# A change to a kernel

A Trainium2 kernel in raw Bass. Each change is traced through the code before it is run; then its result is given, and at the end why.

## The inputs

From the reference program:

~~~python
D_MODEL = 1024
BATCH = 1
SEQ = 512
DEPTH = 2
DEC_BATCH = 8
DEC_SEQ = 1
PAST_LEN = 1024
PAGE_SIZE = 128
ROPE_THETA = 10000.0
LN_EPS = 1e-5
NEG_INF = -1e30
ALPHA = (2 * DEPTH) ** 0.25
BETA = (8 * DEPTH) ** -0.25
N_EVEN = (DEPTH + 1) // 2
N_ODD = DEPTH // 2
WINDOW = 128
SWA_HEADS = 8
SWA_KV_HEADS = 2
SWA_HEAD_DIM = 64
SWA_GROUP = SWA_HEADS // SWA_KV_HEADS
RET_HEADS = 8
RET_DK = 64
RET_DV = 64
RET_CHUNK = 128
SWA_Q_W = SWA_HEADS * SWA_HEAD_DIM
SWA_KV_W = SWA_KV_HEADS * SWA_HEAD_DIM
RET_QK_W = RET_HEADS * RET_DK
RET_V_W = RET_HEADS * RET_DV
EVEN_SPLITS = (SWA_Q_W, SWA_KV_W, SWA_KV_W, RET_QK_W, RET_QK_W, RET_V_W, RET_V_W)
EVEN_IN_W = SWA_Q_W + 2 * SWA_KV_W + 2 * RET_QK_W + 2 * RET_V_W
EVEN_OUT_W = SWA_Q_W + RET_V_W
MLA_HEADS = 8
MLA_Q_RANK = 256
MLA_KV_RANK = 128
MLA_NOPE = 64
MLA_ROPE = 32
MLA_V = 64
MLA_IN_W = MLA_Q_RANK + MLA_KV_RANK + MLA_ROPE
MLA_ROW_W = MLA_KV_RANK + MLA_ROPE
Q_BLOCK = 128
N_MEM = 256
MEM_HEADS = 4
MOE_TOP_K = 2
~~~

The reference program's inputs, by name, type and shape:

~~~text
x_prompt: float32 [1, 512, 1024]
x_sample: float32 [8, 1, 1024]
mem_prompt: float32 [1, 256, 1024]
cache_swa_k: float32 [1, 8, 128, 2, 64]
cache_swa_v: float32 [1, 8, 128, 2, 64]
state_ret: float32 [1, 8, 8, 64, 64]
cache_mla: float32 [1, 80, 128, 160]
page_table: int32 [8, 8]
cache_mem_k: float32 [2, 8, 256, 4, 64]
cache_mem_v: float32 [2, 8, 256, 4, 64]
w_in_even: float32 [1, 1024, 2816]
swa_sink: float32 [1, 8]
ret_gn_g: float32 [1, 512]
ret_gn_b: float32 [1, 512]
w_out_even: float32 [1, 1024, 1024]
w_in_odd: float32 [1, 1024, 416]
mla_q_norm: float32 [1, 256]
mla_kv_norm: float32 [1, 128]
w_uq: float32 [1, 256, 768]
w_uk: float32 [1, 128, 8, 64]
w_uv: float32 [1, 128, 8, 64]
w_out_odd: float32 [1, 512, 1024]
w_mem_q: float32 [2, 1024, 256]
w_mem_k: float32 [2, 1024, 256]
w_mem_v: float32 [2, 1024, 256]
w_mem_o: float32 [2, 256, 1024]
moe_w_group: float32 [2, 1024, 4]
moe_b_group: float32 [2, 4]
moe_w_router: float32 [2, 1024, 16]
moe_b_router: float32 [2, 16]
moe_w_in: float32 [2, 16, 1024, 512]
moe_w_out: float32 [2, 16, 256, 1024]
ln_g: float32 [2, 3, 1024]
ln_b: float32 [2, 3, 1024]
~~~

## The kernel

This version passes the check below. Parts that the changes do not touch are left out, as marked.

~~~python
from contextlib import ExitStack
import numpy as np
import concourse.bass as bass
from concourse import mybir
F32 = mybir.dt.float32
I32 = mybir.dt.int32
U32 = mybir.dt.uint32
ALU = mybir.AluOpType
ACT = mybir.ActivationFunctionType
AX = mybir.AxisListType
P = 128
D = 1024
KD = D // P
SEQ = 512
DB = 8
T = SEQ + DB
HALF = T // 2
NT = 5
ROWS = [128, 128, 128, 128, 8]
PAST = 1024
DEPTH = 2
ALPHA = (2 * DEPTH) ** 0.25
# ... lines 23 to 28 left out
SLOTS = 5
ARENA = 21300
PIECE = 2048
EXTRA_SLOTS = 4
# ... lines 33 to 38 stand in the diff
def tile_cols(t):
    return slice(t * P, t * P + ROWS[t])
def shape_constants():
    f = np.float32
# ... lines 43 to 81 left out
    small[:, LIMITS:LIMITS + STEPS] = CAP * np.arange(1, STEPS + 1)
# ... lines 83 to 87 left out
    before = np.arange(NE)[None, :] < np.arange(NE)[:, None]
    route[:, 2:4] = before.reshape(1, 2, P)
    return {
        "c_ident": np.eye(P, dtype=f),
# ... lines 92 to 177 left out
def decoder_step(nc, io, outs):
# ... lines 179 to 183 left out
    W = []
# ... lines 185 to 221 left out
    for n, (name, src, shape, last) in enumerate(W):
        slots = range(SLOTS + EXTRA_SLOTS if name[0] in ("wi", "wo") else SLOTS)
        slot = min(slots, key=lambda q: J[W[held[q][-1]][3]] if q in held else -1)
        before = held.setdefault(slot, [])
# ... lines 226 to 229 left out
    with ExitStack() as ctx:
        def sb(name, shape, dt=F32):
            return ctx.enter_context(nc.sbuf_tensor(name, shape, dt))
        def sem(name):
            return ctx.enter_context(nc.semaphore(name))
        PS = ctx.enter_context(nc.psum_tensor("PS", [P, 4, 1024], F32))
        ring = sb("ring", [P, SLOTS, PIECE])
        x = sb("x", [P, NT, D])
        xT = sb("xT", [P, KD, T])
        oT = xT
        ident = sb("ident", [P, P])
# ... lines 241 to 247 left out
        lnc = sb("lnc", [P, 3 * DEPTH, 2, KD])
# ... lines 249 to 270 left out
        rms = sb("rms", [P, 2, 4])
# ... lines 272 to 297 left out
        S = part(4, 64)
# ... lines 299 to 325 left out
        xsT = part(2, KD, CAP)
        ex = part(2, 2, CAP)
        actT = part(2, 2, CAP)
# ... lines 329 to 347 left out
        hot_place = part(2 * NT, CAP)
# ... lines 349 to 367 left out
        kvg = part(P)
        qg = part(2)
# ... lines 370 to 374 left out
        krp = part(16, P, at0=qn_at)
        srow = [part(1032, at0=0), part(1032, at0=qr_at - 512)]
        pTn = part(2, P, at0=1032)
        ctx_row = part(2, P, at0=1288)
# ... lines 379 to 395 stand in the diff
        spill_s = [{n: sem(f"spill{l}_{n}") for n in ("weights_in", "xs_in", "pe", "act", "dve", "y_out")} for l in range(DEPTH)]
        n_stored = [0]
        def pair(key):
            return PS[:, J[key] % 4, :]
        def full(eng, key):
            n = J[key]
            eng.wait_ge(pair_full[n % 4], n // 4 + 1)
        def free(ins, key):
            ins.then_inc(pair_free[J[key] % 4], 1)
        def taken(eng, key):
            n = J[key]
            eng.wait_ge(pair_free[n % 4], n // 4 + 1)
        def wview(name):
            n = WI[name]
            shape, slot = W[n][2], PLACE[n][0]
            size = int(np.prod(shape))
            at_ = ARENA - (SLOTS + EXTRA_SLOTS - slot) * PIECE
            v = ring[:, slot, 0:size] if slot < SLOTS else arena[:, at_:at_ + size]
# ... lines 414 to 437 left out
        SCALE = {"swa": 0.125, "mem0": 0.125, "mem1": 0.125, "mla": 96.0 ** -0.5}
        block = ctx.enter_context(nc.Block())
        @block.sync
# ... lines 441 to 450 stand in the diff
                name, src, shape, last = W[n]
                slot, use, before = PLACE[n]
                if before is not None:
                    full(sp, W[before][3])
                if slot >= SLOTS:
                    sp.wait_ge(s["x_ready"], NT * 3 * name[1] + 1)
                sp.dma_start(wview(name), src).then_inc(slot_landed[slot], 16)
            def spilled_weights(l, n):
                sem_ = spill_s[l]
                with spilled(sp, l):
                    for slot in range(3):
                        full(sp, W[max(m for m in range(n) if PLACE[m][0] == slot)][3])
                    for j in range(SPILL):
                        if j:
                            sp.wait_ge(sem_["pe"], 3 * j)
                        e = sp.value_load(spill[0:1, 1 + j:2 + j], min_val=0, max_val=NE - 1)
                        sp.dma_start(ring[:, 0:2, :].rearrange("p a (k n) -> p (a k) n", n=512),
                                     io["moe_w_in"][l, bass.ds(e, 1)].rearrange("o (k p) n -> p (o k) n", p=P)
                                     ).then_inc(sem_["weights_in"], 16)
                        sp.dma_start(ring[:, 2, :].rearrange("p (k n) -> p k n", k=2),
                                     io["moe_w_out"][l, bass.ds(e, 1)].rearrange("o (k p) n -> p (o k) n", p=P)
                                     ).then_inc(sem_["weights_in"], 16)
                    sp.wait_ge(sem_["pe"], 3 * SPILL)
            pages_before = WI[("out", 1, 0)]
            for n in range(len(W)):
                if W[n][0] == ("uk",):
                    spilled_weights(0, n)
                if n == pages_before:
                    sp.wait_ge(s["ptab_in"], 16)
                    sp.wait_ge(s["moe_done"], 1)
                    for b in range(DB):
                        for pg in range(NPAGE):
                            i = b * NPAGE + pg
                            r = sp.value_load(ptab[0:1, i:i + 1], min_val=0, max_val=79)
                            page = io["cache_mla"][0, bass.ds(r, 1)].rearrange("o p r -> p (o r)")
                            sp.dma_start(nat[:, i, :], page[:, 0:P]).then_inc(s["pages_in"], 16)
                            sp.dma_start(natr[:, 32 * i:32 * i + 32], page[:, P:ROW_W]).then_inc(s["pages_in"], 16)
# ... lines 488 to 490 left out
        def _(pool):
            step = [0]
            def load(dst, src, signal):
                pool.dma_start(dst, src).then_inc(s[signal], 16)
            def store(dst, src):
                pool.dma_start(dst, src).then_inc(s["stored"], 16)
                n_stored[0] += 1
            def load_ln(i):
                load(lnb[:, 0, :], io["ln_g"][i // 3, i % 3].partition_broadcast(P), "ln_in")
                load(lnb[:, 1, :], io["ln_b"][i // 3, i % 3].partition_broadcast(P), "ln_in")
            n_rstd = [0]
            def power(v):
                n_rstd[0] += 1
                pool.wait_ge(s["var_ready"], n_rstd[0])
                pool.tensor_tensor(v, v, small[0:v.shape[0], 36:36 + v.shape[1]], ALU.pow).then_inc(s["rstd_ready"], 1)
# ... lines 506 to 508 left out
            def gains(i, t):
                if t == 0:
                    pool.wait_ge(s["ln_in"], 32 * (i + 1))
                    if i % 3 == 1:
                        pool.wait_ge(s["x_out"], 16 * NT * (i // 3 + 1))
# ... lines 514 to 519 left out
            def dispatch(l):
                for t in range(NT):
                    pool.wait_ge(s["ln_norm"], NT * (3 * l + 1) + t + 1)
                    pool.dma_start(x_rows[t * P:t * P + ROWS[t], :], x[0:ROWS[t], t, :]).then_inc(s["x_out"], 16)
                pool.wait_ge(s["x_out"], 16 * NT * (l + 1))
# ... lines 525 to 566 left out
            load(lnc[:, :, :, :], io["ln_by_feature"], "lnc_in")
            pool.dma_start(y_rows.rearrange("(s b) d -> s b d", b=NB)[:, NE:, :], io["c_no_row"].to_broadcast([CAP, SPILL, D])
                           ).then_inc(s["no_rows"], 16)
            load(ptab[:, :], io["page_table"].rearrange("(o b) g -> o (b g)", o=1), "ptab_in")
            for l in range(DEPTH):
# ... lines 572 to 577 left out
            load(gng[:, 0, :], io["ret_gn_g"][0].partition_broadcast(P), "gn_in")
            load(gng[:, 1, :], io["ret_gn_b"][0].partition_broadcast(P), "gn_in")
            full(pool, ("mkT", 1))
            for dst, name in ((Kw, "cache_swa_k"), (Vw, "cache_swa_v")):
                load(dst[0:127, :, :], io[name][0, :, 1:128].rearrange("b s h d -> s b (h d)"), "cache_in")
            taken(pool, ("va",))
            taken(pool, ("kaTok",))
            for b in range(DB):
                load(Kw[127:128, b, :], sRs[b:b + 1, :], "newk_in")
                load(Vw[127:128, b, :], v_tok[b:b + 1, 4, 0:128], "newk_in")
            store(swa_k_p[0, 0].rearrange("s h d -> s (h d)"), ka_tok[:, :])
            store(swa_v_p[0, 0].rearrange("s h d -> s (h d)"), v_tok[:, 3, 0:128])
            pool.wait_ge(s["cache_in"], 32)
            pool.wait_ge(s["newk_in"], 16 * 16)
            for src, dst in ((Kw, swa_k_s), (Vw, swa_v_s)):
                store(dst[0].rearrange("b s h d -> s b (h d)"), src[:, :, :])
            full(pool, ("swO",))
            for par in range(2):
                for b in range(DB):
                    load(Ss[par * 64:par * 64 + 64, b, :, :],
                         io["state_ret"][0, b].rearrange("(j t) k e -> t k j e", t=2)[par], "state_in")
            pool.wait_ge(s["rope_done"], 14)
            pool.wait_ge(s["const_in"], 16 * 7)
            for n in range(1, 4):
                if n > 1:
                    full(pool, ("retO", n - 1))
                pool.tensor_tensor(qd, qrT[:, :, tile_cols(n)], qdec[:, :, :], ALU.mult).then_inc(s["qd_ready"], 1)
                power(st[:, 16:24])
            power(st[:, 16:24])
            pool.wait_ge(s["qd_ready"], 3)
            load(route[:, :, :], io["c_route"], "route_in")
# ... lines 609 to 615 left out
            power(rstd[0:ROWS[0], 0, 0:1])
            power(rstd[0:ROWS[1], 1, 0:1])
            power(st[0:8, 16:24])
            for t in range(2, NT):
                power(rstd[0:ROWS[t], t % 2, 0:1])
            pool.wait_ge(s["gated_ready"], 5)
            full(pool, ("y", 0, 4))
# ... lines 623 to 633 stand in the diff
                    full(pool, ("pkT", 1))
                    load_ln(3)
                    pool.wait_ge(s["stored"], 16 * n_stored[0])
                    powers(3 * l)
                else:
                    pool.wait_ge(s["states_out"], 16 * 2 * (DB + 1))
                for b in range(DB):
                    for dst, name, sg in ((Kc, "cache_mem_k", "kc_in"), (Vc, "cache_mem_v", "vc_in")):
                        load(dst[:, b, :, :], io[name][l, b].rearrange("(c p) h d -> p c (h d)", p=P), sg)
                for t in range(NT):
                    gains(3 * l, t)
                pool.wait_ge(s["x_ready"], NT * (3 * l + 1))
                load_ln(3 * l + 1)
                powers(3 * l + 1)
# ... lines 648 to 655 stand in the diff
                r = ROWS[t]
                pool.wait_ge(s["ln_norm"], NT * 5 + t + 1)
                pool.tensor_tensor(x[0:r, t, :], x[0:r, t, :], lnb[0:r, 1, :], ALU.add).then_inc(s["x_ready"], 1)
                pool.wait_ge(s["x_ready"], NT * 5 + t + 1)
                dst = y_prompt[0, t * P:t * P + P] if t < 4 else y_sample.rearrange("b s d -> (b s) d")
                store(dst, x[0:ROWS[t], t, :])
            pool.wait_ge(s["stored"], 16 * n_stored[0])
        @block.tensor
        def _(pe):
# ... lines 665 to 670 left out
                mm.then_inc(pair_full[J[key] % 4], 1)
            def transpose_x(i, more=None):
                for t in range(NT):
# ... lines 674 to 680 stand in the diff
                    if more:
                        more(t)
            def by_feature(key, lhs, rhs, nk, out_rows=slice(0, P), start=True, last=True):
                o = pair(key)
                for k in range(nk):
# ... lines 686 to 689 left out
            def attention(kind, score, apply, between=lambda n: None):
# ... lines 691 to 696 left out
                def step_t(i):
# ... lines 698 to 702 left out
                    for c in range(w // P):
                        for h in range(g):
                            col = (c * g + h) * P
                            mm = pe.transpose(o[:, col:col + P], b[:, h, c * P:c * P + P], ident[:, :])
# ... lines 707 to 721 left out
            pe.wait_ge(s["ident_in"], 16)
            transpose_x(-1)
            mem_tok = arena[:, 2048:4096].rearrange("p (a b) -> p a b", a=2)
            pe.wait_ge(s["mem_loaded"], 16)
            for m in range(2):
                key = ("memT", m)
                o = open_(key)
                for k in range(KD):
                    mm = pe.transpose(o[:, k * P:k * P + P], mem_tok[:, m, k * P:k * P + P], ident[:, :])
                close(mm, key)
            taken(pe, ("memT", 1))
            for l in range(DEPTH):
# ... lines 734 to 768 left out
            def chunks(what, i, j):
# ... lines 770 to 812 left out
            pe.wait_ge(s["cache_in"], 32)
# ... lines 814 to 965 left out
            def cross_attention(l):
# ... lines 967 to 990 left out
                pe.wait_ge(s["q_wide_ready"], l + 1)
                scores = pair(("msS", l))
                for key in (("kcT", l, 0), ("kcT", l, 1), ("msS", l), ("kcT", l, 2), ("kcT", l, 3), None):
                    if key is not None and key[0] == "kcT":
                        g = key[2]
                        o = open_(key)
                        for bb in range(2):
                            for hc in range(2):
                                for c in range(2):
                                    col = bb * 512 + hc * 256 + c * P
# ... lines 1001 to 1024 left out
                for bank in range(2):
                    for c in range(2):
                        col = (2 * bank + c) * P
                        mm = pe.transpose(o[:, col:col + P], sRm[:, bank, c * P:c * P + P], ident[:, :])
# ... lines 1029 to 1043 left out
            def router_logits(l):
                key = ("rt", l)
                def tile(t):
                    taken(pe, ("xT", 3 * l + 1, t))
                    for k in range(KD):
                        mm = pe.matmul(pair(key)[0:ROWS[t], t * 32:t * 32 + 20], xT[:, k, tile_cols(t)], wr[:, l, k, :],
                                       start=(k == 0), stop=(k == KD - 1))
                    return mm
                def after(t):
                    if t == 0:
                        return
                    if t == 1:
                        open_(key)
                        pe.wait_ge(s["router_in"], 16 * 8)
# ... lines 1058 to 1062 left out
            def experts(l):
# ... lines 1064 to 1073 left out
                pe.wait_ge(s["places_ready"], l + 1)
                for n in range(2 * NT):
                    r = ROWS[n % NT]
                    mm = pe.matmul(o[0:CAP, 0:NB], hot_place[0:r, n, :], hot_block[0:r, n, :], start=(n == 0), stop=(n == 2 * NT - 1))
                close(mm, key)
                def rows_to_features(o, src):
                    for k in range(KD):
                        col = 512 * (k // 4) + CAP * (k % 4)
                        mm = pe.transpose(o[:, col:col + CAP], src[0:CAP, k * P:k * P + P], ident[0:CAP, 0:CAP])
                    return mm
                def hidden(o, w, xT_):
                    for c in range(4):
                        col = 512 * (c // 2) + CAP * (c % 2)
                        for k in range(KD):
                            mm = pe.matmul(o[:, col:col + CAP], w(k)[:, c * P:c * P + P], xT_[:, k, :], start=(k == 0), stop=(k == KD - 1))
                    return mm
                def output(o, w, a):
                    for h in range(2):
                        for c in range(2):
                            mm = pe.matmul(o[0:CAP, 512 * h:512 * h + 512], a[:, c, :], w[:, c, 512 * h:512 * h + 512],
# ... lines 1094 to 1133 left out
            def latent_attention():
                taken(pe, ("xT", 2, 4))
# ... lines 1136 to 1138 left out
                for c in range(4):
                    mm = pe.transpose(o[:, c * P:c * P + P], wview(("uk",))[:, c * P:c * P + P], ident[:, :])
                close(mm, key)
                def oin_back(t):
# ... lines 1143 to 1145 left out
                    pe.wait_ge(s["oin_ready"], t + 1)
# ... lines 1147 to 1176 left out
                def q_rope_back(t):
                    key = ("qrT", t)
                    o = open_(key)
                    pe.wait_ge(s["qrtok_ready"], t + 1)
# ... lines 1181 to 1240 left out
                def page_scores(b):
# ... lines 1242 to 1246 left out
                    for h in range(2):
                        pe.matmul(o[:, 512 * h:512 * h + 512], qlS[:, b, :], ckvp[:, b % 2, 512 * h:512 * h + 512],
                                  start=True, stop=False, skip_group_check=True, **wide(r0))
                        for pg in range(4):
                            col = 512 * h + pg * P
# ... lines 1252 to 1278 left out
                def outputs_back():
# ... lines 1280 to 1282 left out
                    for i in range(2):
                        mm = pe.transpose(o[:, i * P:i * P + P], ctx_row[:, i, :], ident[:, :])
# ... lines 1285 to 1291 left out
                for j in range(4):
                    key = ("uv", j)
                    open_(key)
                    for q in range(2):
                        h = 2 * j + q
                        mm = by_feature(key, lambda k: wview(("uv",))[:, 64 * h:64 * h + 64], lambda k: ctxT[:, h, :], 1,
                                        out_rows=slice(64 * q, 64 * q + 64))
# ... lines 1299 to 1311 left out
        CHUNKS = [(("qa", j), qaT[:, j, :]) for j in range(4)] + [(("ka", j), kaD[:, j, :]) for j in range(2)]
# ... lines 1313 to 1328 left out
        @block.scalar
        def _(act):
            def copy(dst, src):
                return act.activation(dst, src, ACT.Copy)
# ... lines 1333 to 1340 stand in the diff
                for t in range(NT):
                    r = ROWS[t]
# ... lines 1343 to 1349 stand in the diff
            for m in range(2):
                take(("memT", m), memT[:, :, m * P:m * P + P], lambda o: o.rearrange("p (k q) -> p k q", k=KD))
            for l in range(DEPTH):
                if l:
                    act.wait_ge(s["mk_stored"], 1)
                for m in range(2):
# ... lines 1356 to 1358 left out
                    free(copy(mv[:, l, m, :], pair(key)[:, 512:768]), key)
                take(("mkT", l), mkT[:, l, :, :], lambda o: o[:, 0:512].rearrange("p (c q) -> p c q", c=2))
            def swap(i):
# ... lines 1362 to 1365 left out
                for q in range(4):
                    a, b = 32 * q, 32 * (q ^ 1)
                    ins = copy(halves(swapb[a:a + 32, i % 2, :]), halves(pair(key)[b:b + 32, :]))
                ins.then_inc(s["swapped"], 1)
# ... lines 1370 to 1374 left out
            free(copy(v_tok[0:8, 4, 0:P], pair(key)[0:8, 512:640]), key)
            def take_projected(key):
# ... lines 1377 to 1380 left out
                elif key[0] == "vr":
                    i = key[1]
                    if key[2] == 0:
                        take(key, v_tok[:, 0:4, P + 256 * i:P + 256 * i + 256], lambda o: o.rearrange("p (t n) -> p t n", t=4))
                    else:
                        take(key, v_tok[0:8, 4, P + 256 * i:P + 256 * i + 256], lambda o: o[0:8, 0:256])
# ... lines 1387 to 1396 left out
            free(copy(sRs[0:8, :], pair(key)[0:8, P:2 * P]), key)
            take_projected(("qr", 0))
            def attention(kind, between=lambda n: None):
                base = A0[kind]
                blocks = BLOCKS[kind]
                def exps(i):
# ... lines 1403 to 1407 left out
                    for h in range(g):
                        ins = act.activation(prob_view(kind, i)[:, h, :], score_view(kind, i)[:, h, :], ACT.Exp,
# ... lines 1410 to 1443 left out
            for key in SWA_SAMPLE:
                if key[0] in ("vr", "g"):
                    take_projected(key)
                elif key == ("kwT",):
                    take(key, pbuf[:, 0, :], lambda o: o)
                elif key == ("swS",):
                    take(key, sTs.rearrange("p (b k h) -> p k b h", b=8, k=2),
                         lambda o: o.rearrange("p (k n) -> p k n", k=2)[:, :, 0:32].rearrange("p k (b h) -> p k b h", b=8))
                elif key == ("swT",):
                    row_exps(sRs, 64, P, 0.125, True)
                    take(key, pTs_sw, lambda o: o[:, 0:64])
                elif key == ("swO",):
                    take(key, o_swa_s, lambda o: o[:, 0:32].rearrange("p (c b) -> p c b", c=4))
            def take_gated(n):
                r = ROWS[n]
                take(("retG", n), oT[:, 4:8, tile_cols(n)], lambda o: o[:, 0:4 * r].rearrange("p (c q) -> p c q", c=4))
# ... lines 1460 to 1462 left out
            free(act.activation(ks_tok[0:8, :], pair(("skT",))[0:8, 0:512], ACT.Copy, scale=0.125), ("skT",))
            take_gated(3)
            take(("sO",), soT, lambda o: o[:, 0:32].rearrange("p (c b) -> p c b", c=4))
            taken(act, ("sU", 3))
            for par in range(2):
                for b in range(DB):
                    act.dma_start(ret_s[0, b].rearrange("(j t) k e -> t k j e", t=2)[par],
                                  Ss[par * 64:par * 64 + 64, b, :, :]).then_inc(s["states_out"], 16)
                act.dma_start(ret_p[0, 0].rearrange("(j t) k e -> t k j e", t=2)[par], S[par * 64:par * 64 + 64, :, :]
                              ).then_inc(s["states_out"], 16)
            take_gated(4)
            def cross_attention(l):
                for j in range(2):
                    take(("mq", l, j), halves(qmT[:, j, :]), halves)
                act.wait_ge(s["states_out"], 16 * 2 * (DB + 1))
                attention(f"mem{l}")
                act.wait_ge(s["q_wide_zero"], l + 1)
                for h in range(4):
                    q = 64 * (h % 2)
                    ins = copy(q_wide[q:q + 64, h // 2, :, h], qmT[q:q + 64, h // 2, 512:520])
                ins.then_inc(s["q_wide_ready"], 1)
                for g in range(4):
                    take(("kcT", l, g), KcT[:, g % 2, :, :, :], lambda o: o.rearrange("p (a b c) -> p a b c", a=2, b=2))
# ... lines 1486 to 1488 left out
                for i in range(2):
                    ins = act.activation(sRm[:, i, :], pair(key)[:, 512 * i:512 * i + 256], ACT.Exp, bias=st[:, 26 + i:27 + i],
                                         scale=0.125, accum_out=st[:, 28 + i:29 + i])
                free(ins, key)
                take(("msT", l), pTm, lambda o: o[:, 0:512].rearrange("p (i c r) -> p i c r", i=2, c=2))
                take(("msO", l), oT[:, 0:2, 512:520], lambda o: o[:, 0:16].rearrange("p (c b) -> p c b", c=2))
            def experts(l):
                for n in range(2):
                    act.wait_ge(s["router_neg"], 2 * l + n + 1)
                    v = (rA, rs[:, 5:6, :])[n]
                    act.activation(v, v, ACT.Exp).then_inc(s["router_exp"], 1)
                def features(o):
                    return lambda k: o[:, 512 * (k // 4) + CAP * (k % 4):512 * (k // 4) + CAP * (k % 4) + CAP]
                def step_x(e):
                    key = ("moeX", l, e)
                    full(act, key)
                    if e >= 2:
                        full(act, ("moeH", l, e - 2))
                    free(gained(lambda k: xsT[:, e % 2, k, :], features(pair(key)), 3 * l + 1), key)
                def step_h(e):
# ... lines 1509 to 1512 left out
                    act.activation(ex[:, e % 2, :, :], pair(key)[:, 0:2 * CAP].rearrange("p (c q) -> p c q", c=2), ACT.Exp, scale=-1.0
                                   ).then_inc(s["moe_exp"], 1)
                def step_y(e):
# ... lines 1516 to 1518 left out
                    take(key, ybuf[0:CAP, e % 2, :], lambda o: o[0:CAP, :])
                    taken(act, key)
                    act.dma_start(y_rows.rearrange("(s b) d -> s b d", b=NB)[:, e, :], ybuf[0:CAP, e % 2, :]).then_inc(y_out[e % 2], 16)
# ... lines 1522 to 1525 left out
                with spilled(act, l):
                    act.wait_ge(y_out[0], 16 * uses(NE, 2, l, NE - 2))
                    for j in range(SPILL):
                        act.wait_ge(sem_["pe"], 3 * j + 1)
                        gained(lambda k: xsT[:, 0, k, :], features(PS[:, 0, :]), 3 * l + 1).then_inc(sem_["act"], 1)
                        act.wait_ge(sem_["pe"], 3 * j + 2)
                        act.activation(ex[:, 0, :, :], PS[:, 1, 0:2 * CAP].rearrange("p (c q) -> p c q", c=2), ACT.Exp, scale=-1.0
# ... lines 1533 to 1536 left out
                        copy(ybuf[0:CAP, 0, :], PS[0:CAP, 2, :]).then_inc(sem_["act"], 1)
                        act.wait_ge(sem_["act"], 3 * j + 3)
                        act.dma_start(y_rows.rearrange("(s b) d -> s b d", b=NB)[:, NE + j, :], ybuf[0:CAP, 0, :]
                                      ).then_inc(sem_["y_out"], 16)
                for t in range(NT):
                    r = ROWS[t]
                    act.wait_ge(y_in[t], 32 * (l + 1))
                    v = y_of[0:r, 0, t, :]
                    act.activation(v, v, ACT.Copy, scale=rs[0:r, 8, t:t + 1]).then_inc(s["y_scaled"], 1)
            def latent_attention():
                take(("ukT",), ukT, lambda o: o[:, 0:512].rearrange("p (c q) -> p c q", c=4))
                act.wait_ge(s["odd_in"], 32)
                def back(t):
# ... lines 1550 to 1552 left out
                    r = ROWS[t]
                    for c in range(2):
                        act.activation(cqT[:, c, tile_cols(t)], o[:, c * P:c * P + r], ACT.Copy, scale=qg[:, c:c + 1])
                    copy(ckvT[:, tile_cols(t)], o[:, 2 * P:2 * P + r])
                    free(copy(krT4[:, tile_cols(t)], o[:, 3 * P:3 * P + r]), key)
                for t in range(NT):
# ... lines 1559 to 1561 left out
                    if t:
                        act.wait_ge(s["sq_done"], t)
                    act.activation(scratch[0:r, 0:256], pair(key)[0:r, 0:256], ACT.Square, accum_out=rms[0:r, t % 2, 0:1])
                    act.activation(scratch[0:r, 256:384], pair(key)[0:r, 256:384], ACT.Square,
                                   accum_out=rms[0:r, t % 2, 1:2]).then_inc(s["sq_done"], 1)
# ... lines 1567 to 1577 left out
                act.wait_ge(s["qrS_zero"], 1)
                copy(qlS[:, :, 0:8], q_lat[:, :, 512:520].rearrange("p h b -> p b h"))
                full(act, ("qrT", 4))
                for q in range(4):
                    ins = copy(qrS[32 * q:32 * q + 32, q, :, 0:8], pair(("qrT", 4))[32 * q:32 * q + 32, 0:64].rearrange("p (h b) -> p b h", h=8))
# ... lines 1583 to 1606 left out
                for i in range(2):
                    ins = copy(ctxT[:, :, 512 + 4 * i:516 + 4 * i].rearrange("p h b -> p b h"),
# ... lines 1609 to 1612 left out
            act.wait_ge(s["lnc_in"], 16)
# ... lines 1614 to 1624 left out
        def _(dve):
            steps = [0]
            def link(ins):
                ins.then_inc(s["vec_step"], 1)
                steps[0] += 1
                dve.wait_ge(s["vec_step"], steps[0])
            dve.wait_ge(s["const_in"], 16 * 7)
            def rotate_chunk(i):
                key, dst = CHUNKS[i]
# ... lines 1634 to 1638 left out
                dve.tensor_tensor(dst, dst, swapb[:, i % 2, :], ALU.add).then_inc(s["rope_done"], 1)
# ... lines 1640 to 1651 left out
            def attention(kind, between=lambda n: None):
# ... lines 1653 to 1674 left out
                def scale(i):
# ... lines 1676 to 1682 left out
                    for h in range(g):
                        v = prob_view(kind, i)[:, h, :]
                        ins = dve.tensor_scalar(v, v, rowsum[:, m, h:h + 1], None, ALU.mult)
                    ins.then_inc(s["probs_ready"], 1)
# ... lines 1687 to 1708 left out
            def memory_rows_softmax(l):
# ... lines 1710 to 1715 left out
                for i in range(2):
                    ins = dve.tensor_scalar(sRm[:, i, :], sRm[:, i, :], st[:, 30 + i:31 + i], None, ALU.mult)
                ins.then_inc(s["row_probs"], 1)
            dve.wait_ge(s["sink_in"], 32)
# ... lines 1720 to 1725 left out
            def variance(ins):
                ins.then_inc(s["var_ready"], 1)
# ... lines 1728 to 1736 left out
            def new_state(n):
# ... lines 1738 to 1747 left out
                free(dve.tensor_tensor(S[64:P, :, :], u[64:P, :, 64:P], S[64:P, :, :], ALU.add), key)
            def gated(n):
                key = ("retO", n) if n < 4 else ("sOt",)
                r = ROWS[n]
# ... lines 1752 to 1767 left out
                free(dve.tensor_tensor(by_bank, o, mean_b.unsqueeze(3).to_broadcast([r, 2, 4, 64]), ALU.subtract), key)
# ... lines 1769 to 1776 left out
            dve.wait_ge(s["gn_in"], 32)
# ... lines 1778 to 1786 left out
            def new_sample_state(j):
# ... lines 1788 to 1790 left out
                for q in (0, 64):
                    ins = dve.scalar_tensor_tensor(Ss[q:q + 64, :, j, :], Ss[q:q + 64, :, j, :], small[q:q + 64, 12 + j:13 + j],
                                                   u[q:q + 64, :, q:q + 64], ALU.mult, ALU.add)
                free(ins, key)
            def norm(i):
                def stats(t):
                    r = ROWS[t]
                    xt = x[0:r, t, :]
# ... lines 1799 to 1805 stand in the diff
                        free(dve.scalar_tensor_tensor(xt, xt, ALPHA, pair(key)[0:r, :], ALU.mult, ALU.add), key)
                        taken(dve, key)
                    else:
                        n = NT * (i // 3) + t + 1
                        dve.wait_ge(s["y_scaled"], n)
                        y1, y2 = (y_of[0:r, c, t, :] for c in range(2))
                        link(dve.scalar_tensor_tensor(y1, y2, rs[0:r, 9, t:t + 1], y1, ALU.mult, ALU.add))
                        dve.scalar_tensor_tensor(xt, xt, ALPHA, y1, ALU.mult, ALU.add).then_inc(s["combined"], 1)
                        dve.wait_ge(s["combined"], n)
# ... lines 1815 to 1818 left out
                def normalise(t, n):
                    r = ROWS[t]
                    xt = x[0:r, t, :]
                    dve.wait_ge(s["rstd_ready"], n)
                    ins = dve.tensor_scalar(xt, xt, mv_t[0:r, t % 2, 0:1], rstd[0:r, t % 2, 0:1], ALU.subtract, ALU.mult)
                    if i == 3 * DEPTH - 1:
                        link(ins)
# ... lines 1826 to 1831 stand in the diff
                n = stats(0)
                if i == 0:
                    for j in range(2, 4):
                        new_sample_state(j)
                for t in range(NT):
                    more = stats(t + 1) if t + 1 < NT else None
                    normalise(t, n)
# ... lines 1839 to 1844 stand in the diff
                link(dve.tensor_tensor(tmp, v, mb, ALU.is_equal))
                link(dve.tensor_tensor(tmp, tmp, io4, ALU.mult))
                link(dve.tensor_reduce(rs[:, 11, :], tmp, AX.X, ALU.min))
                link(dve.tensor_tensor(out, rs[:, 11, :].unsqueeze(2).to_broadcast([P, NT, 4]), io4, ALU.is_equal))
            def router(l):
# ... lines 1850 to 1854 left out
                free(dve.tensor_tensor(L[0:8, 4, :], o[0:8, 4, 0:20], rb[0:8, l, :], ALU.add), key)
# ... lines 1856 to 1893 left out
                free(dve.tensor_copy(so_far[:, 0, :], ranks[:, 0, :]), key)
# ... lines 1895 to 1941 left out
            def experts(l):
# ... lines 1943 to 1956 left out
                def link_spilled(ins):
                    ins.then_inc(sem_["dve"], 1)
# ... lines 1959 to 1967 left out
            def latent_attention():
                dve.wait_ge(s["odd_in"], 32)
                dve.memset(qlS, 0.0)
                dve.memset(qrS, 0.0).then_inc(s["qrS_zero"], 1)
                for t in range(NT):
# ... lines 1973 to 1979 left out
                    dve.wait_ge(s["sq_done"], t + 1)
# ... lines 1981 to 1989 left out
                    dve.tensor_copy(kr4[0:r, t % 2, :].rearrange("p (a b) -> p a b", a=4),
                                    kr.unsqueeze(1).to_broadcast([r, 4, 32])).then_inc(s["oin_ready"], 1)
                def rotate(t):
# ... lines 1993 to 1995 left out
                    if t:
                        dve.wait_ge(s["qrtok_ready"], t)
# ... lines 1998 to 2003 left out
                    free(dve.tensor_tensor(u[:, :, 16:32], o[:, :, 0:16], tab[:, :, 48:64].to_broadcast([r, 8, 16]), ALU.mult), key)
                    taken(dve, key)
                    if t < 4:
                        dve.tensor_tensor(q, q, u, ALU.add).then_inc(s["qrtok_ready"], 1)
                    else:
                        link(dve.tensor_tensor(q, q, u, ALU.add))
                        dve.tensor_copy(qr_rep[0:8, :, :].rearrange("p h (a e) -> p h a e", a=4),
                                        q.unsqueeze(2).to_broadcast([8, 8, 4, 32])).then_inc(s["qrtok_ready"], 1)
                def take(key, dst, src):
                    full(dve, key)
                    free(dve.tensor_copy(dst, src), key)
                for j in (0, 2):
                    take(("qn", j), halves(qnT[:, j, :]), halves(pair(("qn", j))))
                rotate(0)
                for h in (0, 2, 4, 6):
                    take(("ql", h), halves(q_lat[:, h, :]), halves(pair(("ql", h))))
# ... lines 2020 to 2024 left out
                for i in range(2):
                    own = small[:, OWN + 8 * i:OWN + 8 * i + 8]
                    ins = dve.tensor_tensor(srow[i][:, 1024:1032], pair(key)[:, 512 * i:512 * i + 8], own, ALU.add)
                free(ins, key)
# ... lines 2029 to 2041 left out
                def page_latents(b):
                    if b % 2 == 0:
                        take(("pcT", b), ckvp[:, b % 2, :], pair(("pcT", b)))
                for b in (0, 2, 4):
                    page_latents(b)
                page_maxima(0)
                page_scale(0)
                page_latents(6)
                page_maxima(1)
# ... lines 2051 to 2056 stand in the diff
            memory_rows_softmax(0)
            norm(1)
            dve.wait_ge(s["router_in"], 16 * 8)
            experts(0)
# ... lines 2061 to 2069 left out
_INS = ["x_prompt", "x_sample", "mem_prompt", "cache_swa_k", "cache_swa_v", "state_ret", "cache_mla", "page_table",
        "cache_mem_k", "cache_mem_v", "w_in_even", "swa_sink", "ret_gn_g", "ret_gn_b", "w_out_even", "w_in_odd",
        "mla_q_norm", "mla_kv_norm", "w_uq", "w_uk", "w_uv", "w_out_odd", "w_mem_q", "w_mem_k", "w_mem_v", "w_mem_o",
# ... lines 2073 to 2075 left out
def kernel(**inputs):
# ... lines 2077 to 2081 left out
    arrays, io = {}, {}
# ... lines 2083 to 2090 left out
    ln_g, ln_b = (given[n].reshape(3 * DEPTH, 1, KD, P) for n in ("ln_g", "ln_b"))
# ... lines 2092 to 2096 left out
        io[name] = nc.dram_tensor(f"in_{name}_dram", a.shape, _mybir.dt.from_np(a.dtype), kind="ExternalInput").ap()
# ... lines 2098 to 2102 left out
~~~

## The check

Each version is built for the chip and then run in the instruction-level simulator with its race detector on. The run must end, and the outputs must be finite and agree with the reference within bounds. A version can fail by a data race, a semaphore race, a deadlock, NaN or inf, wrong values, a read of memory that it has not written, or a refusal by the build. The simulator fills memory that was never written with NaN and refuses most reads of bytes that still belong to an earlier tile.

## Change 1, to the kernel above

~~~diff
--- before.py
+++ after.py
@@ -33,6 +33,7 @@
 CAP = 96
 SPILL = 2 * T // (CAP + 1)
 NB = NE + SPILL
+SHARE = 5
 STEPS = (T - 1) // CAP
 LIMITS, TOKENS, FILLED, IOTA, OWN = 44, 52, 57, 60, 192
 EIN_W = 2816
@@ -379,17 +380,18 @@
         qr_rep = part(8, P, at0=768)
         pTp = pT[:, :, :].rearrange("p a (g r) -> p a g r", g=NPAGE)
         ckvp = pbuf
-        names = ["x_loaded", "mem_loaded", "const_in", "ident_in", "router_in", "sink_in", "gn_in", "cache_in",
+        names = ["mem_loaded", "const_in", "ident_in", "router_in", "sink_in", "gn_in", "cache_in",
                  "state_in", "newk_in", "kc_in", "vc_in", "odd_in", "ptab_in", "pages_in", "ln_in", "stored",
                  "mk_stored", "var_ready", "rstd_ready", "x_ready", "ln_norm", "swapped", "rope_done", "negmax_ready", "probs_ready",
                  "vec_step", "act_step", "pool_step", "g_exp", "qd_ready", "vm_ready", "gated_ready",
                  "row_neg", "row_exp", "row_probs", "router_neg", "router_exp", "moe_exp",
                  "moe_done", "picks_ready", "places_ready", "route_in", "no_rows", "lnc_in",
-                 "x_out", "q_wide_zero", "q_wide_ready", "states_out", "y_scaled", "combined", "sq_done", "qrS_zero", "oin_ready", "qrtok_ready"]
+                 "x_out", "xT_shared", "q_wide_zero", "q_wide_ready", "states_out", "y_scaled", "combined", "sq_done", "qrS_zero", "oin_ready", "qrtok_ready"]
         s = {n: sem(n) for n in names}
         pair_full = [sem(f"pair_full{i}") for i in range(4)]
         pair_free = [sem(f"pair_free{i}") for i in range(4)]
         slot_landed = [sem(f"slot_landed{i}") for i in range(SLOTS + EXTRA_SLOTS)]
+        x_in = [sem(f"x_in{t}") for t in range(NT)]
         xs_in = [sem(f"xs_in{i}") for i in range(3)]
         y_out = [sem(f"y_out{i}") for i in range(2)]
         y_in = [sem(f"y_in{t}") for t in range(NT)]
@@ -441,10 +443,10 @@
         def _(sp):
             def load(dst, src, signal):
                 sp.dma_start(dst, src).then_inc(s[signal], 16)
+            load(ident[:, :], io["c_ident"], "ident_in")
             for t in range(NT):
                 src = io["x_prompt"][0, t * P:t * P + P] if t < 4 else io["x_sample"].rearrange("b s d -> (b s) d")
-                load(x[0:ROWS[t], t, :], src, "x_loaded")
-            load(ident[:, :], io["c_ident"], "ident_in")
+                sp.dma_start(x[0:ROWS[t], t, :], src).then_inc(x_in[t], 16)
             load(arena[:, 2048:4096].rearrange("p (a b) -> p a b", a=2),
                  io["mem_prompt"][0].rearrange("(m p) d -> p m d", p=P), "mem_loaded")
             def load_piece(n):
@@ -623,11 +625,7 @@
             load_ln(0)
             for l in range(DEPTH):
                 if l == 1:
-                    load(kvg[:, :], io["mla_kv_norm"][0].partition_broadcast(P), "odd_in")
-                    pool.dma_start(qg[:, :], io["mla_q_norm"][0].rearrange("(k p) -> p k", p=P),
-                                   allow_slow_non_contiguous=True).then_inc(s["odd_in"], 16)
                     for t in range(NT):
-                        power(rms[0:ROWS[t], t % 2, 2:4])
                         pool.wait_ge(s["oin_ready"], t + 1)
                         dst = mla_p[0, 0, t * P:t * P + P] if t < 4 else mla_s[0].rearrange("b s r -> (b s) r")
                         store(dst, rows[0:ROWS[t], t, :])
@@ -648,8 +646,14 @@
                 dispatch(l)
                 powers(3 * l + 2)
                 if l == 0:
+                    load(kvg[:, :], io["mla_kv_norm"][0].partition_broadcast(P), "odd_in")
+                    pool.dma_start(qg[:, :], io["mla_q_norm"][0].rearrange("(k p) -> p k", p=P),
+                                   allow_slow_non_contiguous=True).then_inc(s["odd_in"], 16)
                     for t in range(NT):
+                        if t:
+                            power(rms[0:ROWS[t - 1], (t - 1) % 2, 2:4])
                         gains(2, t)
+                    power(rms[0:ROWS[NT - 1], (NT - 1) % 2, 2:4])
                     pool.wait_ge(s["x_ready"], NT * 3)
                     pool.nop().then_inc(s["moe_done"], 1)
             for t in range(NT):
@@ -674,7 +678,7 @@
                     key = ("xT", i, t)
                     o = open_(key)
                     r = ROWS[t]
-                    pe.wait_ge(s["x_loaded"], 16 * NT) if i < 0 else pe.wait_ge(s["ln_norm"], NT * i + t + 1)
+                    pe.wait_ge(x_in[t], 16) if i < 0 else pe.wait_ge(s["ln_norm"], NT * i + t + 1)
                     for k in range(KD):
                         mm = pe.transpose(o[:, k * r:k * r + r], x[0:r, t, k * P:k * P + P], ident[0:r, 0:r])
                     close(mm, key)
@@ -1333,8 +1337,8 @@
             def take(key, dst, src):
                 full(act, key)
                 free(copy(dst, src(pair(key)) if callable(src) else src), key)
-            def gained(dst, src, i):
-                for k in range(KD):
+            def gained(dst, src, i, chunks=range(KD)):
+                for k in chunks:
                     ins = act.activation(dst(k), src(k), ACT.Identity, scale=lnc[:, i, 0, k:k + 1], bias=lnc[:, i, 1, k:k + 1])
                 return ins
             def take_xT(i):
@@ -1343,7 +1347,10 @@
                     if i >= 0:
                         key = ("xT", i, t)
                         full(act, key)
-                        free(gained(lambda k: xT[:, k, tile_cols(t)], lambda k: pair(key)[:, k * r:k * r + r], i), key)
+                        dst, src = lambda k: xT[:, k, tile_cols(t)], lambda k: pair(key)[:, k * r:k * r + r]
+                        gained(dst, src, i, range(SHARE - 1))
+                        act.wait_ge(s["xT_shared"], NT * i + t + 1)
+                        free(gained(dst, src, i, range(SHARE - 1, SHARE)), key)
                         continue
                     take(("xT", i, t), xT[:, :, tile_cols(t)], lambda o: o[:, 0:KD * r].rearrange("p (k q) -> p k q", k=KD))
             take_xT(-1)
@@ -1799,7 +1806,7 @@
                     if i:
                         dve.wait_ge(s["x_ready"], NT * (i - 1) + t + 1)
                     else:
-                        dve.wait_ge(s["x_loaded"], 16 * NT)
+                        dve.wait_ge(x_in[t], 16)
                     if i % 3 < 2:
                         key = ("y", i, t)
                         full(dve, key)
@@ -1826,6 +1833,14 @@
                         dve.wait_ge(s["ln_in"], 32 * (i + 1))
                         ins = dve.tensor_tensor(xt, xt, lnb[0:r, 0, :], ALU.mult)
                     ins.then_inc(s["ln_norm"], 1)
+                def to_xT(t):
+                    key = ("xT", i, t)
+                    r = ROWS[t]
+                    full(dve, key)
+                    for k in range(SHARE, KD):
+                        ins = dve.tensor_scalar(xT[:, k, tile_cols(t)], pair(key)[:, k * r:k * r + r], lnc[:, i, 0, k:k + 1],
+                                                lnc[:, i, 1, k:k + 1], ALU.mult, ALU.add)
+                    ins.then_inc(s["xT_shared"], 1)
                 if i == 0:
                     for j in range(2):
                         new_sample_state(j)
@@ -1839,6 +1854,10 @@
                     n = more
                     if i == 0 and t == 0:
                         gated(4)
+                    if i < 3 * DEPTH - 1 and t:
+                        to_xT(t - 1)
+                if i < 3 * DEPTH - 1:
+                    to_xT(NT - 1)
             def first_max(out, m, v, tmp):
                 mb = m.unsqueeze(2).to_broadcast([P, NT, 4])
                 io4 = small[:, 32:36].unsqueeze(1).to_broadcast([P, NT, 4])
@@ -2051,6 +2070,7 @@
                 page_scale(1)
             def wide_queries(l):
                 dve.memset(q_wide, 0.0).then_inc(s["q_wide_zero"], 1)
+            dve.wait_ge(s["lnc_in"], 16)
             norm(0)
             wide_queries(0)
             attention("mem0")
~~~

### Trace

1. The hunks, in order.
- `SHARE = 5`: a new constant.
- `names`: `x_loaded` is dropped and `xT_shared` added. Five new semaphores `x_in[t]`.
- SP: the `ident` load moves to the front. Each x tile increments its own `x_in[t]` by 16.
- Pool, `l == 1`: the `kvg` and `qg` loads and `power(rms...)` leave this loop.
- Pool, `l == 0` after `powers(2)`: those loads arrive here, and the five `power(rms...)` calls are interleaved with `gains(2, t)`.
- PE `transpose_x`: waits on `x_in[t]` for i < 0.
- ACT `gained`: takes a `chunks` argument. `take_xT` handles k 0..3, waits on `xT_shared`, handles k 4, then frees.
- DVE `stats`: waits on `x_in[t]`.
- DVE `to_xT`: reads `pair(("xT", i, t))` for k 5..7, writes `xT`, increments `xT_shared`. It is called inside and after the loop of `norm`.
- DVE: waits on `lnc_in` before `norm(0)`.

2. `x_in` and the semaphore count. Each `x_in[t]` has one DMA of 16, and PE and DVE both wait for 16, so one increment meets each wait. No printed line uses `x_loaded` any more. The net growth is five semaphores, small against the 256 on the core, of which some are reserved.

3. `xT_shared` counts. `to_xT` runs for i = 0..4 and t = 0..4, with one increment each in DVE order. The increment for (i, t) is number 5i+t+1: (0,0) gives 1, (2,3) gives 14, (4,4) gives 25. ACT waits for `NT * i + t + 1`, the same numbers. The chunks are ACT 0..3, ACT 4 and DVE 5..7, so all eight are written. `free` follows the wait on `xT_shared`, so `taken(pe, ("xT", ...))` covers the DVE writes to `xT` and the DVE reads of the pair.

4. PSUM banks, t < 4. `PS` is `[P, 4, 1024]` fp32, so a pair is two banks of 512 columns. With r = 128, chunk k occupies columns 128k..128k+127.
- ACT k = 0..3 reads columns 0..511, the first bank.
- DVE k = 5..7 reads columns 640..1023, the second bank.
- ACT k = 4 reads columns 512..639, the second bank, but only after `act.wait_ge(s["xT_shared"], ...)`.
The increment sits on the last DVE instruction only, and the DVE queue is strict FIFO. For these four tiles the two engines do not meet in one bank.

5. PSUM banks, t = 4. `ROWS[4] = 8`, and PE writes `o[:, k * r:k * r + r]`, so all eight chunks lie in columns 0..63 of the first bank.
- ACT: `full(act, key)`, then `gained(dst, src, i, range(SHARE - 1))` reads columns 0..31 on 128 partitions.
- DVE: `full(dve, key)`, then reads columns 40..63 on 128 partitions.
Does anything order the two? Both wait only on the same `pair_full` value. ACT's wait on `xT_shared` comes after its first four reads, and DVE waits on nothing from ACT. The Trainium skill, "PSUM — Partial Sum Buffer", states that any two of the three engines on one bank × quadrant at once raise a collision error. It includes a ScalarE read against a VectorE read, also at disjoint columns. DVE reaches `to_xT(4)` directly after `normalise(4)` and `to_xT(3)`, and both engines are released by the one PE increment. This is an unordered same-bank access in every i from 0 to 4, first at key ("xT", 0, 4).

6. Deadlock at `norm(0)`: DVE now blocks on PE inside `norm`. The DVE order for i = 0 is normalise(0), `gated(4)`, stats(2), normalise(1), to_xT(0), and so on.
- `to_xT(0)` needs PE to close ("xT",0,0), which needs `ln_norm` ≥ 1 (already given) and a free pair.
- That pair last served a job four earlier. `stats(t+1)` runs before `normalise(t)`, so by to_xT(0) DVE has freed y tiles 0..2.
- If the job order is y0..y4, xT0..xT4, then xT0 needs y1, xT1 needs y2, xT2 needs y3, xT3 needs y4, and xT4 needs xT0 freed. At to_xT(1) y3 is free, and at to_xT(2) y4 is free. xT0 is freed by ACT after increment 1. No cycle forms under that order.
The job list and `open_` are left out, so the order is not confirmed.

7. `router_logits` hooks into `transpose_x` for i = 1 and 4. `tile(t)` waits `taken(pe, ("xT", 3l+1, t))`, and `after(0)` returns at once. So PE, after closing xT(t) for t ≥ 1, waits for xT(t) itself to be freed. That needs to_xT(t), which DVE runs after normalise(t+1) (for t = 4, after to_xT(3)), and PE has already closed that key. DVE reaches it without waiting on a later transpose. The chain advances.

8. Pool reordering and `rstd_ready`. `power` counts `var_ready` in call order. The Pool order is now powers(2), loads, gains(2,0), power(rms0), gains(2,1), and so on up to power(rms4). The order among `power` calls is unchanged: five for norm 2, five for rms, then powers(3).
- power(rms0) needs DVE in `latent_attention` at t = 0, after norm(2) including to_xT(4). That needs ACT's `sq_done` ≥ 1 and PE past `taken(pe, ("xT", 2, 4))`.
- The transposes wait on `ln_norm`, not on `x_ready`. The printed part of `gains` waits on `ln_in` and `x_out`.
- gains(2,1..4) now come behind power(rms0..3). A cycle would need the projection to depend on `x_ready` ≥ 12 or on `moe_done`.
- `moe_done` gates SP at `WI[("out",1,0)]`, a piece later than the input projection as far as the names show. The `slot >= SLOTS` wait concerns `wi` and `wo` only.
- DVE's chain for rms t needs PE's `open_` of later jobs and `oin_back`, which wait on `oin_ready` from DVE itself.
The body of `gains` and the W order are left out. The printed lines show no cycle.

9. The moved `kvg` and `qg` loads. Both are `part(...)` views of `arena`. They are now issued before `x_ready` ≥ 15, right after `powers(2)`. The fifth power waits for the variance of tile 4, which follows `stats(4)` of norm 2 and its reads of `y_of`. `y_scaled` and the expert work precede that through DVE's waits. The offsets of `part` are left out, so an overlap with live MoE buffers cannot be summed. Readers still wait for `odd_in` ≥ 32, fed by exactly two DMAs.

10. Operands and hazards of `to_xT`.
- It has one PSUM tensor input and two fp32 SBUF pointer scalars from `lnc`, which is legal. `lnc_in` ≥ 16 is now waited on DVE.
- mult then add matches `scale*x + bias`.
- `oT = xT`, so earlier PE reads of `oT` matter. They come before the transposes on PE, and `full(dve, key)` covers them as it does for ACT.
- Neighbours on DVE write `x`, `mv_t` or other `xT` columns, so there is no same-engine read-after-write.

11. Weighing. The counts, operands and new waits close in steps 2 to 4, 7 and 10. Steps 6, 8 and 9 show no fault in the printed lines but lean on unseen ones, so a hang or an arena race remains only possible. Step 5 is unordered on every schedule: ACT and DVE read the first bank of pair ("xT", 0, 4) with no semaphore between them. It arises in `norm(0)`, ahead of the Pool reordering in step 8. The forecast is a data race by PSUM bank conflict. A pass is possible only if the detector ignores read-against-read in one bank.

Verdict before the run: it fails with a data race (chance of passing: 27 in 100).

### Result

The version failed with a data race.

~~~text
PsumBankConflict: PSUM bank conflict (core 0): Activation READ(PS) and the earlier DVE READ(PS) both use PSUM bank 6, partitions 0-31, and nothing orders them: the earlier instruction is DVE instruction #272 and engine Activation is only synchronized with DVE instructions through #269.
Prior Instruction I-10785 : DVE TensorScalarPtr out=[dt.float32@xT_set+4152:[[4160, 128], [1, 8]]] in=[dt.float32@PS_set+3128:[[4096, 128], [1, 8]], dt.float32@lnc_set+7:[[96, 128], [1, 1]], dt.float32@lnc_set+15:[[96, 128], [1, 1]]] op0=AluOpType.mult reverse0=False op1=AluOpType.add reverse1=False apply_transpose=False is_tensor_scalar_addr=False is_scalar_tensor_tensor=False is_tensor_tensor_scan=False negate_second_output=False  update:S[xT_shared]++1
Current Instruction I-8842 : ACT Activation wait:S[pair_full3]>=26 out=[dt.float32@xT_set+512:[[4160, 128], [1, 8]]] in=[dt.float32@PS_set+3072:[[4096, 128], [1, 8]], dt.float32@lnc_set+8:[[96, 128], [1, 1]], dt.float32@lnc_set:[[96, 128], [1, 1]], 0] func=ActivationFunctionType.Identity 
~~~

## Trying a fix

Step 5 found it. The message's DVE read at `PS_set+3128` is chunk 7 of key ("xT", 0, 4); the Activation read at 3072 is chunk 0, both in bank 6. A repair can separate their banks: stride P puts chunks 4 to 7 in bank 7 and keeps the split and counts.

~~~diff
--- before.py
+++ after.py
@@ -681,5 +681,5 @@
                     pe.wait_ge(x_in[t], 16) if i < 0 else pe.wait_ge(s["ln_norm"], NT * i + t + 1)
                     for k in range(KD):
-                        mm = pe.transpose(o[:, k * r:k * r + r], x[0:r, t, k * P:k * P + P], ident[0:r, 0:r])
+                        mm = pe.transpose(o[:, k * P:k * P + r], x[0:r, t, k * P:k * P + P], ident[0:r, 0:r])
                     close(mm, key)
                     if more:
@@ -1348,10 +1348,10 @@
                         key = ("xT", i, t)
                         full(act, key)
-                        dst, src = lambda k: xT[:, k, tile_cols(t)], lambda k: pair(key)[:, k * r:k * r + r]
+                        dst, src = lambda k: xT[:, k, tile_cols(t)], lambda k: pair(key)[:, k * P:k * P + r]
                         gained(dst, src, i, range(SHARE - 1))
                         act.wait_ge(s["xT_shared"], NT * i + t + 1)
                         free(gained(dst, src, i, range(SHARE - 1, SHARE)), key)
                         continue
-                    take(("xT", i, t), xT[:, :, tile_cols(t)], lambda o: o[:, 0:KD * r].rearrange("p (k q) -> p k q", k=KD))
+                    take(("xT", i, t), xT[:, :, tile_cols(t)], lambda o: o[:, 0:KD * P].rearrange("p (k q) -> p k q", k=KD)[:, :, 0:r])
             take_xT(-1)
             for m in range(2):
@@ -1839,5 +1839,5 @@
                     full(dve, key)
                     for k in range(SHARE, KD):
-                        ins = dve.tensor_scalar(xT[:, k, tile_cols(t)], pair(key)[:, k * r:k * r + r], lnc[:, i, 0, k:k + 1],
+                        ins = dve.tensor_scalar(xT[:, k, tile_cols(t)], pair(key)[:, k * P:k * P + r], lnc[:, i, 0, k:k + 1],
                                                 lnc[:, i, 1, k:k + 1], ALU.mult, ALU.add)
                     ins.then_inc(s["xT_shared"], 1)
~~~

With stride P, ACT's chunks 0 to 3 stay in the first bank and DVE's chunks 5 to 7 in the second for every tile; ACT's chunk 4 follows `xT_shared`. The writer and all three readers change together, so values and counts stay. The last chunk ends at column 904 of 1024. The remaining risk is a fault that the early stop hid: the moved `kvg` and `qg` loads or the Pool order, both partly left out. A pass is the likelier outcome. Chance of passing: 80 in 100.

The patched version passed the check.

The pass confirms that stride P removes the conflict in the simulator; the patched version was not run on a chip. It cures the fault by layout: in the sample tile too, Activation's chunks 0 to 3 and DVE's chunks 5 to 7 now lie in different banks. It adds no wait, and it keeps `SHARE = 5`, the split for the sample tile and the `xT_shared` counts. The moved loads and the Pool order passed with it, but no run tested either hunk alone.

## Why change 1 failed

The rule comes from the Trainium skill, "PSUM — Partial Sum Buffer": two engines must not use one bank × quadrant at once, even as two readers of disjoint columns. Before the change ACT alone read this pair after `full`, so the packed layout `k * r` was harmless.

A chip would be harmed whenever the reads overlap in time: that page reports status 1004 and wrong data for colliding readers, with a smaller share of wrong elements for smaller reads (not run for this kernel).

The trace in hindsight. Step 5 decided it, and the doubt in step 11 is settled: the detector does count read against read in one bank. Steps 6, 8 and 9 rested on left-out lines: the job order (assumed in step 6), the body of `gains`, the W order and the `part` offsets. The patched version leaves DVE's waits in `norm`, the Pool reordering and the moved loads as change 1 made them, and no deadlock or arena race appeared there in the simulator.

To carry over. When the evacuation of a PSUM tile is split between ScalarE and VectorE, compute each engine's bank for every tile size, the short last tile included. Where both engines use one bank and quadrant, order them with a wait or move one of them to another bank or quadrant. Offsets such as `k * r` that span two banks at r = 128 fall into one bank at r = 8.
